# A change to a kernel

A Trainium2 kernel in Tile for eight cores. Each change is traced through the code before it is run; then its result is given, and at the end why.

## The inputs

From the reference program:

~~~python
D_MODEL = 1024
BATCH = 1
SEQ = 1024
DEPTH = 2
CHUNK = 64
Q_BLOCK = 128
HEAD_DIM = 64
N_FOX_HEADS = D_MODEL // HEAD_DIM
FOX_WIDTH = N_FOX_HEADS * HEAD_DIM
N_DIFF_HEADS = D_MODEL // (2 * HEAD_DIM)
DIFF_QK_WIDTH = N_DIFF_HEADS * HEAD_DIM
DIFF_V_DIM = 2 * HEAD_DIM
DIFF_WIDTH = N_DIFF_HEADS * DIFF_V_DIM
N_A_LAYERS = DEPTH // 2
N_B_LAYERS = DEPTH - N_A_LAYERS
NUM_BUCKETS = 32
MAX_DISTANCE = 128
RMS_EPS = 1e-6
NEG_INF = -1e30
kernel_name = "yoco_fox_diffattn_hybrid"
_drawn_inputs = setup_float32
def setup_float32(seed: int = 0) -> dict:
    key = jax.random.key(0)
    ks = jax.random.split(key, 24)
    f32 = jnp.float32
    D = D_MODEL
    a_in_cols = 4 * FOX_WIDTH + N_FOX_HEADS
    b_in_cols = 2 * DIFF_QK_WIDTH + DIFF_WIDTH
    kv_cols = 2 * DIFF_QK_WIDTH + DIFF_WIDTH
    def nrm(k, shape, scale):
        return jax.random.normal(k, shape, f32) * scale
    def gain(k, shape):
        return 1.0 + 0.05 * jax.random.normal(k, shape, f32)
    return {
        "x": jax.random.normal(ks[0], (BATCH, SEQ, D), f32),
        "a_norm": gain(ks[1], (N_A_LAYERS, D)),
        "a_w_in": nrm(ks[2], (N_A_LAYERS, D, a_in_cols), D ** -0.5),
        "a_b_f": jax.random.uniform(ks[3], (N_A_LAYERS, N_FOX_HEADS), f32, 1.0, 4.0),
        "a_q_norm": gain(ks[4], (N_A_LAYERS, HEAD_DIM)),
        "a_k_norm": gain(ks[5], (N_A_LAYERS, HEAD_DIM)),
        "a_w_out": nrm(ks[6], (N_A_LAYERS, FOX_WIDTH, D), FOX_WIDTH ** -0.5),
        "kv_norm": gain(ks[7], (D,)),
        "kv_w": nrm(ks[8], (D, kv_cols), D ** -0.5),
        "kv_k_norm": gain(ks[9], (2, HEAD_DIM)),
        "rel_bias": nrm(ks[10], (NUM_BUCKETS, 2, N_DIFF_HEADS), 0.5),
        "b_norm": gain(ks[11], (N_B_LAYERS, D)),
        "b_w_in": nrm(ks[12], (N_B_LAYERS, D, b_in_cols), D ** -0.5),
        "b_q_norm": gain(ks[13], (N_B_LAYERS, 2, HEAD_DIM)),
        "b_lam_q1": nrm(ks[14], (N_B_LAYERS, HEAD_DIM), 0.1),
        "b_lam_k1": nrm(ks[15], (N_B_LAYERS, HEAD_DIM), 0.1),
        "b_lam_q2": nrm(ks[16], (N_B_LAYERS, HEAD_DIM), 0.1),
        "b_lam_k2": nrm(ks[17], (N_B_LAYERS, HEAD_DIM), 0.1),
        "b_sub_norm": gain(ks[18], (N_B_LAYERS, DIFF_V_DIM)),
        "b_w_out": nrm(ks[19], (N_B_LAYERS, DIFF_WIDTH, D), DIFF_WIDTH ** -0.5),
    }
def setup_float32(seed=0):
    import zlib
    import numpy as np
    out = dict(_drawn_inputs(seed))
    spreads = {}
    factors = {'a_q_norm': 6.064,
     'a_k_norm': 5.214,
     'kv_k_norm': 2.72,
     'b_q_norm': 3.099,
     'b_lam_q1': 8.0,
     'b_sub_norm': 3.406}
    for name, (base, spread) in spreads.items():
        noise = np.random.default_rng([zlib.crc32(name.encode()), seed]).standard_normal(out[name].shape)
        drawn = base * np.exp(spread * noise) if base else spread * noise
        out[name] = __import__('jax').numpy.asarray(drawn.astype(out[name].dtype))
    for name, factor in factors.items():
        out[name] = (out[name] * factor).astype(out[name].dtype)
    return out
def setup_inputs():
    return {k: jnp.asarray(v).astype(jnp.bfloat16) for k, v in setup_float32(0).items()}
~~~

## The kernel

This version passes the check below. Parts that the changes do not touch are left out, as marked.

~~~python
import math
import numpy as np
import ml_dtypes
import concourse.bass as bass
from concourse import mybir
AF = mybir.ActivationFunctionType
ALU = mybir.AluOpType
AX = mybir.AxisListType
F32 = mybir.dt.float32
F16 = mybir.dt.float16
BF = mybir.dt.bfloat16
S = 1024
D = 1024
NCH = 8
NH = 2
EPS = 1e-6
NEG = -1e30
MSC = 64.0
LAMBDA_INIT = 0.8 - 0.6 * math.exp(-0.3)
def input_shard_spec():
    return {"rel_bias": (None, None, ("core_a", "core_b", "hbm"))}
def _bucket(rel):
    n = abs(rel)
    b = 16 if rel > 0 else 0
    if n < 8:
        return b + n
    for v, lo in ((15, 91), (14, 64), (13, 46), (12, 32), (11, 23), (10, 16), (9, 12), (8, 8)):
        if n >= lo:
            return b + v
def _consts():
    p = np.arange(128)
    ident = np.eye(128, dtype=np.float32)
    m1 = np.where(p[None, :] > p[:, None], NEG, 0.0)
    m2 = m1.T
    b1 = np.zeros((128, 64))
    b1[:64] = NEG
    b2 = np.zeros((128, 64))
    b2[64:] = NEG
    ones = np.ones((128, 128))
    blk = np.kron(np.eye(2), np.ones((64, 64)))
    cb = np.concatenate([ident, m1, m2, b1, b2, ones, blk], 1).astype(ml_dtypes.bfloat16)
    tri = (p[:, None] <= p[None, :]).astype(np.float32)
    aug = np.zeros((128, 4))
    for h in range(2):
        aug[64 + 2 * h:66 + 2 * h, h] = MSC
        aug[96 + h, 2 + h] = MSC
    cf = np.concatenate([tri, ones, aug], 1).astype(np.float32)
    oh = np.zeros((32, 768), np.float32)
    for j in range(384):
        oh[_bucket(j - 255), j] += 1
# ... lines 51 to 53 left out
class _Task:
    __slots__ = ("eng", "dur", "fn", "deps", "acq", "rel", "lat", "prio", "start", "end", "users", "idx", "left", "tail", "alt")
    def __init__(self, eng, dur, fn, deps, acq, rel, lat):
        self.eng, self.dur, self.fn, self.lat = eng, dur, fn, lat
        self.deps = [d for d in deps if d is not None]
        self.acq, self.rel = acq, rel
        self.users = []
        self.start = self.end = None
        self.alt = None
class _Plan:
    SLOTS = {"s": 4, "po": 2, "m": 2, "sq": 2, "f": 2, "gt": 2, "e": 2, "P": 6, "ctx": 3, "un": 2}
    TICK = 3413.0
    HOPS = {"PE": 200, "ACT": 175, "DVE": 155}
    PREFER = {}
    def __init__(self):
        self.tasks = []
        self.bonus = 0
    def hop(self, a, b):
        return 0 if a == b else self.HOPS.get(a, 100)
    def add(self, eng, dur, fn, deps=(), acq=(), rel=(), lat=0, alt=None):
        t = _Task(eng, dur, fn, deps, acq, rel, lat)
        t.alt = alt
        t.idx = len(self.tasks)
        kind = ".".join(w for w in fn.__qualname__.split(".")[2:] if w[0] not in "<d")
        t.prio = self.bonus + self.PREFER.get(kind, 0)
        self.tasks.append(t)
        return t
# ... lines 81 to 90 left out
        cols = {}
# ... lines 92 to 145 left out
def kernel(tc, ins, outs):
    nc = tc.nc
    out = outs[0]
    G = [list(range(8))]
    cb_np, cf_np, oh_np = _consts()
    cb_d = nc.inline_tensor(cb_np, name="cb")
    cf_d = nc.inline_tensor(cf_np, name="cf")
# ... lines 153 to 156 left out
    with ExitStack() as es:
        cp = es.enter_context(tc.sbuf_pool(name="cp", bufs=1))
        wk = es.enter_context(tc.sbuf_pool(name="wk", bufs=2))
# ... lines 160 to 164 left out
        dp = es.enter_context(tc.tile_pool(name="dp", bufs=1, space=bass.MemoryType.DRAM))
        def mm(o, l, r, start=True, stop=True):
            nc.tensor.matmul(o, l, r, start=start, stop=stop)
        es.enter_context(tc.manual_schedule())
        U = {}
        own = {}
        for L in "AB":
            for j in range(2):
                U[L, j] = cp.tile([128, NCH, 8, 64], F16, name=f"U{L}{j}")
                own[L, j] = cp.tile([128, NCH, 64], F16, name=f"own{L}{j}")
        recv = {}
        for L in "AB":
            for j in range(2):
                recv[L, j] = cp.tile([128, 8, 64], F16, name=f"recv{L}{j}")
        fin = [cp.tile([64, 8, D], BF, name=f"fin{j}") for j in range(2)]
# ... lines 180 to 182 left out
        gra = cp.tile([8, 128], BF, name="gra")
        nc.scalar.dma_start(out=gra[:], in_=ins["a_norm"][0].rearrange("(c p) -> c p", p=128))
        cbt = cp.tile([128, 768], BF, name="cbt")
        nc.scalar.dma_start(out=cbt[:], in_=cb_d[:, :])
        grow = cp.tile([21, 128], BF, name="grow")
        for r, src in ((16, ins["a_q_norm"]), (17, ins["a_k_norm"])):
# ... lines 189 to 194 left out
        xo = cp.tile([128, D], BF, name="xo")
        xr = ins["x"][0].rearrange("(j r p) d -> j r p d", j=2, p=64)
        for j in range(2):
            nc.sync.dma_start(out=xo[j * 64:(j + 1) * 64, :], in_=xr[j, bass.ds(pid, 1), :, :].rearrange("o p d -> (o p) d"))
        cft = cp.tile([128, 260], F32, name="cft")
        trif, onesf = cft[:, 0:128], cft[:, 128:256]
        idb = cbt[:, 0:128]
        mA1, mA2 = cbt[:, 128:256], cbt[:, 256:384]
        mB1, mB2 = cbt[:, 384:448], cbt[:, 448:512]
        onesb, blkb = cbt[:, 512:640], cbt[:, 640:768]
        wA = cp.tile([128, NCH, 514], BF, name="wA")
# ... lines 206 to 208 left out
        bfb = cp.tile([128, 2], BF, name="bfb")
        nc.sync.dma_start(out=bfb[:], in_=ins["a_b_f"][0:1, bass.ds(pid * 2, 2)].broadcast_to([128, 2]))
        epst = cp.tile([128, 1], F32, name="epst")
        nc.vector.memset(epst[:], EPS)
        onet = cp.tile([128, 1], F32, name="onet")
        nc.vector.memset(onet[:], 1.0)
        id16 = cp.tile([128, 128], F16, name="id16t")
        qa, ka, va = {}, {}, {}
        for L in "AB":
            qa[L] = cp.tile([128, 2, S], F16, name=f"qa{L}")
            ka[L] = cp.tile([128, 2, S], F16, name=f"ka{L}")
        va["A"] = cp.tile([128, 8, 2, 65], F16, name="vaA")
        va["B"] = cp.tile([128, 8, 129], F16, name="vaB")
        sg = {L: cp.tile([128, S], F16, name=f"sg{L}") for L in "AB"}
        pre = cp.tile([128, 8, 2], F32, name="pre")
        nc.vector.memset(pre[:], 0.0)
        dz = cp.tile([128, 512], F16, name="dz")
# ... lines 226 to 230 left out
        def rsqrt(dst, src, scale, tmp):
            nc.scalar.activation(tmp, src, AF.Ln, bias=epst[0:src.shape[0], :], scale=scale)
            nc.scalar.activation(dst, tmp, AF.Exp, scale=-0.5)
        ssx = cp.tile([128, 1], F32, name="ssx")
        dg = cp.tile([128, 128], F16, name="dg")
        sqx = wk.tile([128, D], BF, name="sqx", tag="gt")
        nc.scalar.activation(sqx[:], xo[:], AF.Square, accum_out=ssx[:])
        rx = cp.tile([128, 2], F32, name="rx")
        rsqrt(rx[:, 0:1], ssx[:], 1.0 / D, rx[:, 1:2])
        nc.vector.tensor_copy(id16[:], idb)
        gaf = cp.tile([128, 8], F32, name="gaf")
        pw = psM.tile([128, 512], F32, name="pw", tag="m")
        for k in range(12):
            mm(pw[:], dz[:, 0:128], dz[:])
        pga = psM.tile([128, 8], BF, name="pga", tag="m")
# ... lines 246 to 248 left out
        def bcast(dst, src, **pat):
            s = cc.sems[next(semi)]
            n = cc.remote_dma_broadcast_einops(dst, src, remote_sem=s, **pat)
            return lambda: cc.wait_inc(s, n, acquire=[dst])
        def allgather(L, j, k):
            cs = slice(4 * k, 4 * k + 4)
            return bcast(U[L, j][:, cs, :, :], own[L, j][:, cs, :], repeat="R p k c -> S p k R c")
        pts = [psS.tile([128, 4, 128], F32, name="pt", tag="s") for k in range(2)]
# ... lines 257 to 259 left out
        for j in range(2):
            for k in range(2):
                cs = slice(4 * k, 4 * k + 4)
                nc.vector.tensor_tensor(own["A", j][:, cs, :], pts[k][:, :, j * 64:(j + 1) * 64], gaf[:, cs].unsqueeze(2).broadcast_to([128, 4, 64]), op=ALU.mult)
                waits.append(allgather("A", j, k))
            if j == 0:
                nc.vector.tensor_copy(wA[0:1, 0, 512:513], own["A", 0][0:1, 7, 0:1])
                nc.vector.tensor_copy(cft[0:1, 0:1], own["A", 0][0:1, 7, 0:1])
                nc.sync.dma_start(out=wA[:, :, 512:514], in_=awr[:, :, bass.ds(pid * 2 + 4096, 2)])
                nc.sync.dma_start(out=cft[:], in_=cf_d[:, :])
        nc.vector.tensor_copy(wA[0:1, 0, 128:129], own["A", 1][0:1, 7, 0:1])
        nc.sync.dma_start(out=wA[:, :, 128:256], in_=awr[:, :, bass.ds(pid * 128 + 3 * 1024, 128)])
        xT = cp.tile([128, NCH, 128], BF, name="xT")
        pt = psS.tile([128, NCH, 128], BF, name="ptx", tag="s")
# ... lines 274 to 276 left out
        gf = cp.tile([128, 21], F32, name="gf")
        pg = psM.tile([128, 21], BF, name="pg", tag="m")
        nc.tensor.transpose(pg[:], grow[:], idb[0:21, 0:21])
        nc.vector.tensor_copy(gf[:], pg[:])
        for col, v in ((16, 0.125), (18, 0.125), (20, 1.0 - LAMBDA_INIT)):
            nc.vector.tensor_scalar(gf[:, col:col + 1], gf[:, col:col + 1], v, None, op0=ALU.mult)
        for k in range(8):
            mm(pw[:], dz[:, 0:128], dz[:])
        for wait in waits:
            wait()
        u0 = U["A", 0]
        wo = {"A": cp.tile([128, NCH, D], BF, name="woA"), "B": cp.tile([128, NCH, D], BF, name="woB")}
        wB = cp.tile([128, NCH, 512], F16, name="wB")
# ... lines 290 to 292 left out
        oht = cp.tile([32, 768], BF, name="oht")
        relb = cp.tile([32, 2], BF, name="relb")
        lamv = cp.tile([128, 4, 64], BF, name="lamv")
# ... lines 296 to 299 left out
        nc.vector.tensor_copy(wo["A"][0:1, 0, 0:1], u0[0:1, 0, 0, 0:1])
# ... lines 301 to 310 left out
        PE, ACT, DVE, POOL, SP = "PE", "ACT", "DVE", "POOL", "SP"
        def T(eng, dur, fn, deps=(), acq=(), rel=(), lat=0, alt=None):
            return plan.add(eng, dur, fn, deps, acq, rel, lat, alt)
        def at(t):
            return plan.add("-%d" % len(plan.tasks), 0, lambda: None, lat=t)
        def cols(*ns):
            return sum(max(64, n) for n in ns) * 0.52
        def cA(n, sb=False):
            return (93 if sb else 52) + n * 0.833
        def cD(n):
            return 65 + n * 1.042
        arrive = {("A", 0): [at(0), at(1450)], ("A", 1): [at(3350), at(4850)]}
        loaded = {"wF": at(3500), "cft": at(4300), "gate": at(6500), "woA": at(16600), "small": at(11000), "wB": at(23600), "woB": at(30100)}
        augA = []
        for h in range(2):
            augA.append(T(DVE, 396, lambda h=h: nc.vector.tensor_scalar(qa["A"][64:96, h, :], qa["A"][64:96, h, :], cft[64:96, 256 + h:257 + h], None, op0=ALU.add), [loaded["cft"]]))
            augA.append(T(DVE, 396, lambda h=h: nc.vector.tensor_scalar(ka["A"][96:128, h, :], ka["A"][96:128, h, :], cft[96:128, 258 + h:259 + h], None, op0=ALU.add), [loaded["cft"]]))
        kT, qT, vT, sT, cT = {}, {}, {}, {}, {}
        zf = [cp.tile([128, 4, 2], F32, name=f"zf{j}") for j in range(2)]
        def proj(L, j):
# ... lines 331 to 335 left out
            def wide(lo, dep):
                st = {}
                def part(k):
                    def fn():
                        if k == 0:
                            st["ps"] = psS.tile([128, 512], F32, name="wide", tag="s")
                        for c in range(2 * k, 2 * k + 2):
                            mm(st["ps"][:], w[:, c, lo:lo + 128], u[:, c, :, :].rearrange("p r t -> p (r t)"), start=c == 0, stop=c == NCH - 1)
                    return fn
# ... lines 345 to 348 left out
            def normed(lo, dst, g, dep):
                st, w0, w1 = wide(lo, dep)
                def square():
                    st["sq"] = wk.tile([128, 512], BF, name="sq", tag="sq")
                    nc.scalar.activation(st["sq"][:], st["ps"][:], AF.Square)
                def ones():
                    st["pn"] = psM.tile([128, 512], F32, name="pnq", tag="m")
                    mm(st["pn"][:], blkb, st["sq"][:])
                def ln():
                    st["f"] = wk.tile([128, 512], F32, name="rs", tag="f")
                    nc.scalar.activation(st["f"][:], st["pn"][:], AF.Ln, bias=epst[:], scale=1.0 / 64)
                def ex():
                    nc.scalar.activation(st["f"][:], st["f"][:], AF.Exp, scale=-0.5)
                def unit():
                    st["un"] = wk.tile([128, 512], F16, name="un", tag="un")
                    nc.vector.tensor_tensor(st["un"][:], st["ps"][:], st["f"][:], op=ALU.mult)
                def out(h, eng):
                    hs = slice(h * 64, h * 64 + 64)
                    def fn():
                        d, x, sc = dst[L][0:64, h, js], st["un"][hs, :], gf[hs, g:g + 1]
                        if eng == ACT:
                            nc.scalar.activation(d, x, AF.Copy, scale=sc)
                        else:
                            (nc.vector if eng == DVE else nc.gpsimd).tensor_scalar(d, x, sc, None, op0=ALU.mult)
                    return fn
# ... lines 374 to 386 left out
            for k in range(2):
                st = {}
                def vmm(t, k=k, st=st):
                    def fn():
                        if t == 0:
                            st["pv"] = psM.tile([128, 2, n], F32, name="pv", tag="m")
                        tt = 2 * k + t
                        for c in range(NCH):
                            mm(st["pv"][:, t, :], u[:, c, 2 * tt:2 * tt + 2, :].rearrange("p r t -> p (r t)"), w[:, c, 384:384 + n], start=c == 0, stop=c == NCH - 1)
                    return fn
                def vcp(eng, k=k, st=st):
                    i = j * 4 + 2 * k
                    if L == "A":
                        return lambda: eng(va[L][:, i:i + 2, :, 0:64], st["pv"][:, :, 0:128].rearrange("p t (h d) -> p t h d", h=2))
                    return lambda: eng(va[L][:, i:i + 2, 0:128], st["pv"][:, :, :])
                def zadd(k=k, st=st):
                    nc.vector.tensor_tensor(zf[j][:, 2 * k:2 * k + 2, :], st["pv"][:, :, 128:130], bfb[:].unsqueeze(1).broadcast_to([128, 2, 2]), op=ALU.add)
# ... lines 404 to 412 left out
            def floor(st=st):
                st["gt"] = wk.tile([128, 512], F32, name="gt", tag="gt")
                nc.vector.tensor_scalar(st["gt"][:], st["ps"][:], -60.0, None, op0=ALU.max)
            def e1(st=st):
                st["e"] = wk.tile([128, 512], F32, name="e", tag="e")
                nc.scalar.activation(st["e"][:], st["gt"][:], AF.Exp, scale=-1.0)
            def e2(st=st):
                nc.scalar.activation(st["e"][:], st["e"][:], AF.Ln, bias=onet[:, :])
            def e3(st=st):
                nc.scalar.activation(st["e"][:], st["e"][:], AF.Exp, scale=-1.0)
            def gate(st=st):
                nc.gpsimd.tensor_tensor(sg[L][:, js], st["gt"][:], st["e"][:], op=ALU.mult)
            g0 = T(DVE, cD(512), floor, [w1], acq=["gt"], rel=[(w0, "s")])
# ... lines 426 to 429 left out
        def forget(j, vts):
            st = {}
            def f1():
                st["na"] = cp.tile([128, 4, 2], F32, name=f"na{j}")
                nc.scalar.activation(st["na"][:], zf[j][:], AF.Abs)
                nc.scalar.activation(st["na"][:], st["na"][:], AF.Exp, scale=-1.0)
                nc.scalar.activation(st["na"][:], st["na"][:], AF.Ln, bias=onet[:, :])
            def f2(eng):
                def fn():
                    st["nl"] = cp.tile([128, 4, 2], F32, name=f"nl{j}")
                    eng.scalar_tensor_tensor(st["nl"][:], zf[j][:], 0.0, st["na"][:], op0=ALU.min, op1=ALU.subtract)
                    eng.tensor_scalar(st["nl"][:], st["nl"][:], -1.0, None, op0=ALU.mult)
                    for t in range(4):
                        i = j * 4 + t
                        if i < 7:
                            eng.tensor_tensor(pre[:, i + 1, :], pre[:, i, :], st["nl"][:, t, :], op=ALU.add)
                return fn
            def f3():
                st["pc"] = psM.tile([128, 4, 2], F32, name="pc", tag="m")
                mm(st["pc"][:], trif, st["nl"][:], start=True, stop=False)
                mm(st["pc"][:], onesf, pre[:, j * 4:j * 4 + 4, :], start=False, stop=True)
            def f4():
                hl = st["hl"] = cp.tile([128, 4, 2, 2], F16, name=f"hl{j}")
                nc.vector.tensor_scalar(hl[:, :, :, 0], st["pc"][:], 1.0 / MSC, None, op0=ALU.mult)
                nc.vector.scalar_tensor_tensor(hl[:, :, :, 1], st["pc"][:], 1.0 / MSC, hl[:, :, :, 0], op0=ALU.mult, op1=ALU.subtract)
            def f5():
                st["pr"] = psM.tile([4, 512], F32, name="pr", tag="m")
                for t in range(4):
                    mm(st["pr"][:, t * 128:(t + 1) * 128], st["hl"][:, t, :, :].rearrange("p a b -> p (a b)"), id16[:])
            def f6(h, eng):
                return lambda: eng(ka["A"][64:68, h, j * 512:(j + 1) * 512], st["pr"][:])
# ... lines 461 to 469 left out
        oT = {(L, j): cp.tile([128, 512], F16, name=f"oT{L}{j}") for L in "AB" for j in range(2)}
        msel = cp.tile([128, 16, 2], BF, name="msel")
        mxs = cp.tile([128, 16, 2, 2], F32, name="mxs")
        sub = cp.tile([128, 8, 3], F32, name="sub")
        recip = cp.tile([128, 16, 2], F32, name="recip")
        eT = {}
        def attn(L, i):
            W = (i + 1) * 128
# ... lines 478 to 484 left out
            def s1(h, ck):
                n0, n1 = ck * 512, min(ck * 512 + 512, W)
                adds = []
                if L == "A":
                    if n1 == W:
                        adds.append((i * 128, W, idb, lambda: mA1))
                else:
                    lo = max(i * 128 - 96, n0, 0)
                    if lo < n1:
                        adds.append((lo, n1, id16[:], lambda: T1[h][:, 256 - (W - lo):256 - (W - n1)]))
                    if n1 == W:
                        adds.append((W - 64, W, idb, lambda: mB1))
                def fn():
                    ps = st["s1", h, ck] = psS.tile([128, 512], F32, name="s1", tag="s")
                    mm(ps[:, 0:n1 - n0], qa[L][:, h, qs], ka[L][:, h, n0:n1], start=True, stop=not adds)
                    for k, (lo, hi_, l_, r_) in enumerate(adds):
                        mm(ps[:, lo - n0:hi_ - n0], l_, r_(), start=False, stop=k == len(adds) - 1)
                def red():
                    o = ms[:, h:h + 1] if nck == 1 else mx[:, h, ck:ck + 1]
                    nc.vector.tensor_reduce(out=o, in_=st["s1", h, ck][:, 0:n1 - n0], axis=AX.X, op=ALU.max)
                deps = [qT[L, j][h], kT[L, ck][h]]
                deps += [cT[ck][1 + h], augA[2 * h], augA[2 * h + 1]] if L == "A" else [prepB]
                a = T(PE, cols(n1 - n0, *(x[1] - x[0] for x in adds)), fn, deps, acq=["s"])
                return T(DVE, cD(n1 - n0), red, [a], rel=[(a, "s")])
            red = [s1(h, ck) for h in range(NH) for ck in range(nck)]
            if nck > 1:
                red = [T(DVE, 70, lambda: nc.vector.tensor_tensor(ms, mx[:, :, 0], mx[:, :, 1], op=ALU.max), red)]
            def pmm():
                st["pm"] = psM.tile([2, 128], F32, name="pm", tag="m")
                mm(st["pm"][:], ms, idb)
            def row():
                nc.scalar.activation(qa[L][96:98, :, qs], st["pm"][:].unsqueeze(1).broadcast_to([2, 2, 128]), AF.Copy, scale=-1.0 / MSC)
            p = T(PE, 128, pmm, red, acq=["m"])
            rw = T(ACT, cA(256), row, [p], rel=[(p, "m")])
            def s2(h, ck):
                b0, b1 = ck * 4, min(ck * 4 + 4, i + 1)
                n = (b1 - b0) * 128
                w = []
                for kb in range(b0, b1):
                    w += [128] + ([128] if kb == i or (L == "B" and kb == i - 1) else []) + ([64] if L == "B" and kb == i else [])
                def fn():
                    if h == 0 and ck == 0:
                        st["bank"] = psO.tile([128, 512], F32, name="po")
                        st["po"] = st["bank"][:, 0:260].rearrange("p (h d) -> p h d", h=2)
                    ps = st["s2", h, ck] = psS.tile([128, 512], F32, name="s2", tag="s")
                    for kb in range(b0, b1):
                        o = ps[:, (kb - b0) * 128:(kb - b0 + 1) * 128]
                        ksl = slice(kb * 128, (kb + 1) * 128)
                        near = kb == i or (L == "B" and kb == i - 1)
                        mm(o, ka[L][:, h, ksl], qa[L][:, h, qs], start=True, stop=not near)
                        if near:
                            if L == "A":
                                mm(o, idb, mA2, start=False, stop=True)
                            elif kb == i - 1:
                                mm(o[:, 0:96], id16[:], T2[h][:, 0:96], start=False, stop=True)
                            else:
                                mm(o, id16[:], T2[h][:, 128:256], start=False, stop=False)
                                mm(o[:, 0:64], idb, mB2, start=False, stop=True)
                def ex():
                    st["P", h, ck] = pp.tile([128, 512], BF, name="P")
                    nc.scalar.activation(st["P", h, ck][:, 0:n], st["s2", h, ck][:, 0:n], AF.Exp)
                def pv():
                    for kb in range(b0, b1):
                        v = va[L][:, kb, h, :] if L == "A" else va[L][:, kb, :]
                        mm(st["po"][:, h, 0:dv + 1], st["P", h, ck][:, (kb - b0) * 128:(kb - b0 + 1) * 128], v, start=kb == 0, stop=kb == i)
                a = T(PE, cols(*w), fn, [rw, st.get("sa")], acq=["s", "po"] if not st.get("first") else ["s"])
                if not st.get("first"):
                    st["first"] = a
                e = T(ACT, cA(n), ex, [a, st.get("ex")], acq=["P"], rel=[(a, "s")])
                st["sa"], st["ex"] = a, e
                x = T(PE, cols(dv + 1) * (b1 - b0), pv, [e, vT[L, ck][0], vT[L, ck][1], st.get("pv")], rel=[(e, "P")])
                st["pv"] = x
# ... lines 557 to 559 left out
            def norm_a():
                nc.vector.reciprocal(rv, st["po"][:, :, dv])
                st["og"] = wk3.tile([128, 128], F16, name="og")
                nc.vector.tensor_tensor(st["og"][:].rearrange("p (h d) -> p h d", h=2), st["po"][:, :, 0:64], rv.unsqueeze(2).broadcast_to([128, 2, 64]), op=ALU.mult)
            def norm_b1():
                nc.vector.reciprocal(rv, st["po"][:, :, dv])
                nc.vector.tensor_tensor(rv[:, 1:2], rv[:, 1:2], neglam[:], op=ALU.mult)
                t1 = st["t1"] = wk3.tile([128, 128], F32, name="t1")
                nc.vector.tensor_scalar(t1[:], st["po"][:, 0, 0:128], rv[:, 0:1], None, op0=ALU.mult)
                t2 = st["t2"] = wk3.tile([128, 128], F32, name="t2")
                nc.vector.scalar_tensor_tensor(t2[:], st["po"][:, 1, 0:128], rv[:, 1:2], t1[:], op0=ALU.mult, op1=ALU.add)
                st["og"] = wk3.tile([128, 128], F16, name="og")
            def norm_b2():
                so = sub[:, i, :]
                nc.scalar.activation(st["t1"][:], st["t2"][:], AF.Square, accum_out=so[:, 0:1])
                rsqrt(so[:, 2:3], so[:, 0:1], 1.0 / 128, so[:, 1:2])
            def norm_b3():
                nc.vector.tensor_scalar(st["og"][:], st["t2"][:], sub[:, i, 2:3], None, op0=ALU.mult)
            def tr():
                if L == "A":
                    st["pt"] = st["bank"][:, 400:464].bitcast(F16)
                else:
                    st["pt"] = psM.tile([128, 128], F16, name="pto", tag="m")[:]
                nc.tensor.transpose(st["pt"], st["og"][:], id16[:])
            def ev():
                dst = oT[L, j][:, tq * 128:(tq + 1) * 128]
                if L == "A":
                    nc.vector.tensor_tensor(dst, st["pt"], sg[L][:, qs], op=ALU.mult)
                else:
                    nc.vector.scalar_tensor_tensor(dst, st["pt"], gf[:, 20:21], sg[L][:, qs], op0=ALU.mult, op1=ALU.mult)
# ... lines 590 to 598 left out
        def a2a(L, j):
            st = {}
            def go():
                st["w"] = bcast(recv[L, j][:], oT[L, j][:], rearrange="R e (S c) -> S e R c")
            a = T(POOL, 300, go, [eT[L, i] for i in range(4 * j, 4 * j + 4)], lat=2100)
            rT[L, j] = T(POOL, 60, lambda: st["w"](), [a])
        hT = [cp.tile([128, NCH, 64], F32, name=f"hT{j}") for j in range(2)]
        def outproj(L, j, dst, resid, deps):
            res = []
            prev = None
            for k in range(2):
                st = {}
                for c in range(4):
                    def fn(c=c, k=k, st=st):
                        if c == 0:
                            st["ph"] = psM.tile([128, 4, 64], F32, name="ph", tag="m")
                        for e in range(NCH):
                            mm(st["ph"][:, c, :], wo[L][:, e, (4 * k + c) * 128:(4 * k + c + 1) * 128], recv[L, j][:, e, :], start=e == 0, stop=e == NCH - 1)
                    prev = T(PE, 266, fn, [prev] if prev else [rT[L, j], loaded["wo" + L]], acq=["m"] if c == 0 else ())
                    if c == 0:
                        first = prev
                cs = slice(4 * k, 4 * k + 4)
                res.append(T(DVE, cD(256), lambda cs=cs, st=st: nc.vector.tensor_tensor(dst[:, cs, :], st["ph"][:], resid[:, cs, :], op=ALU.add), [prev] + deps, rel=[(first, "m")]))
            return res
        hD = {}
        def hstage(j):
# ... lines 625 to 627 left out
            def sq(k):
                def fn():
                    if k == 0:
                        st["hs"] = wk.tile([128, NCH, 64], BF, name="hs")
                    cs = slice(4 * k, 4 * k + 4)
                    nc.scalar.activation(st["hs"][:, cs, :], hT[j][:, cs, :], AF.Square)
                return fn
            def ones():
                st["pn"] = psM.tile([128, 64], F32, name="pn", tag="m")
                for c in range(NCH):
                    mm(st["pn"][:], onesb, st["hs"][:, c, :], start=c == 0, stop=c == NCH - 1)
            def rs():
                lh = wk.tile([128, 64], F32, name="lh")
                st["rh"] = wk.tile([128, 64], F32, name="rh")
                rsqrt(st["rh"][:], st["pn"][:], 1.0 / D, lh[:])
            def mul(k):
                cs = slice(4 * k, 4 * k + 4)
                return lambda: nc.vector.tensor_tensor(own["B", j][:, cs, :], hT[j][:, cs, :], st["rh"][:].unsqueeze(1).broadcast_to([128, 4, 64]), op=ALU.mult)
            def go(k):
                def fn():
                    st["w", k] = allgather("B", j, k)
                return fn
# ... lines 650 to 660 left out
        def outstage(j):
            st = {}
            yT = cp.tile([128, NCH, 64], BF, name=f"yT{j}")
            a = outproj("B", j, yT, hT[j], hD[j])
            y = cp.tile([64, D], BF, name=f"y{j}")
            for k in range(2):
                ds = slice(k * 512, k * 512 + 512)
                def tr(k=k):
                    st["py", k] = psM.tile([64, 4, 128], BF, name="py", tag="m")
                    for c in range(4):
                        nc.tensor.transpose(st["py", k][:, c, :], yT[:, 4 * k + c, :], idb)
                def cpy(eng, k=k, ds=ds):
                    return lambda: eng(y[:, ds], st["py", k][:].rearrange("p a b -> p (a b)"))
                def go(k=k, ds=ds):
                    st["w", k] = bcast(fin[j][:, :, ds], y[:, ds], repeat="R p c -> S p R c")
                def wait(k=k):
                    st["w", k]()
                def store(ds=ds):
                    nc.sync.dma_start(out=out[0, j * 512:(j + 1) * 512, ds].rearrange("(r p) d -> p r d", p=64), in_=fin[j][:, :, ds])
                x = T(PE, 290, tr, [a[k]], acq=["m"])
                b = T(DVE, 335, cpy(nc.vector.tensor_copy), [x], rel=[(x, "m")], alt=[(ACT, 478, cpy(nc.scalar.copy))])
                t = T(POOL, 300, go, [b], lat=2950)
                t = T(POOL, 60, wait, [t])
                T(SP, 500, store, [t], lat=3700)
        T1, T2 = {}, {}
        neglam = cp.tile([128, 1], F32, name="neglam")
        for h in range(2):
            T1[h] = cp.tile([128, 256], F16, name=f"T1{h}")
            T2[h] = cp.tile([128, 256], F16, name=f"T2{h}")
        def prep_b():
            fills = []
            for t in (qa["B"], ka["B"]):
                for h in range(2):
                    z = T(POOL, 890, lambda t=t, h=h: nc.gpsimd.memset(t[64:128, h, :], 0.0))
                    if t is ka["B"]:
                        z = T(DVE, 340, lambda t=t, h=h: nc.vector.tensor_scalar(t[96:128, h, :], t[96:128, h, :], cft[96:128, 258 + h:259 + h], None, op0=ALU.add), [z])
                    fills.append(z)
            folds = []
            def fold(eng, c, g0, lo):
                return lambda: eng.tensor_scalar(wB[:, c, lo:lo + 256], wBr[:, c, lo:lo + 256], gf[:, g0 + c:g0 + c + 1], None, op0=ALU.mult)
            for g0, lo in ((8, 256), (0, 0)):
# ... lines 702 to 704 left out
            def rbf():
                st["rb"] = cp.tile([32, 2, 128], BF, name="rb")
                nc.gpsimd.tensor_copy(st["rb"][:], relb[:].unsqueeze(2).broadcast_to([32, 2, 128]))
            r = T(POOL, 400, rbf, [loaded["small"]])
            last = []
            for h in range(2):
                cps = []
                for k in range(2):
                    def pbm(h=h, k=k):
                        st["pb", h, k] = psM.tile([128, 384], F32, name="pb", tag="m")
                        mm(st["pb", h, k][:], st["rb"][:, h, :], oht[:, k * 384:(k + 1) * 384])
                    def pbc(eng, h=h, k=k):
                        def fn():
                            if k == 0:
                                st["vb", h] = wk.tile([128, 768], F16, name="vb")
                            eng(st["vb", h][:, k * 384:(k + 1) * 384], st["pb", h, k][:])
                        return fn
                    a = T(PE, 275, pbm, [r], acq=["m"])
                    cps.append(T(ACT, cA(384), pbc(nc.scalar.copy), [a] + cps, rel=[(a, "m")], alt=[(DVE, cD(384), pbc(nc.vector.tensor_copy))]))
                def scratch(h=h):
                    st["scr", h] = dp.tile([128, 768], F16, name=f"scr{h}")
                    nc.sync.dma_start(out=st["scr", h][:], in_=st["vb", h][:])
                def skewed(h=h):
                    scr = st["scr", h]
                    def skew(off, n):
                        return bass.AP(tensor=scr[:].tensor, offset=scr[:].offset + off, ap=[[767, 128], [1, n]])
                    nc.sync.dma_start(out=T1[h][:], in_=skew(127, 256))
                    nc.sync.dma_start(out=T2[h][:, 0:128], in_=skew(384 + 255, 128))
                    nc.sync.dma_start(out=T2[h][:, 128:256], in_=skew(384 + 127, 128))
                a = T(SP, 400, scratch, cps, lat=2500)
                last.append(T(SP, 1200, skewed, [a], lat=2500))
            def lam1():
                st["pl"] = cp.tile([128, 2, 64], F32, name="pl")
                lv = lamv[:].rearrange("p (a b) d -> p a b d", b=2)
                nc.vector.tensor_tensor(st["pl"][:], lv[:, :, 0, :], lv[:, :, 1, :], op=ALU.mult)
                st["ls"] = cp.tile([128, 2], F32, name="lsum")
                nc.vector.tensor_reduce(out=st["ls"][:], in_=st["pl"][:], axis=AX.X, op=ALU.add)
            def lam2():
                nc.scalar.activation(st["ls"][:], st["ls"][:], AF.Exp)
            def lam3():
                nc.vector.tensor_tensor(neglam[:], st["ls"][:, 1:2], st["ls"][:, 0:1], op=ALU.subtract)
                nc.vector.tensor_scalar(neglam[:], neglam[:], -LAMBDA_INIT, None, op0=ALU.add)
# ... lines 747 to 750 left out
        BONUS = {("A", 0): 40000, ("A", 1): 0, ("B", 0): 10000, ("B", 1): 0}
        prepB, foldB = prep_b()
        for L in "AB":
# ... lines 754 to 763 left out
~~~

## The check

Each version is built for the chip and then run in the instruction-level simulator with its race detector on. The run must end, and the outputs must be finite and agree with the reference within bounds. A version can fail by a data race, a semaphore race, a deadlock, NaN or inf, wrong values, a read of memory that it has not written, or a refusal by the build. The simulator fills memory that was never written with NaN and refuses most reads of bytes that still belong to an earlier tile. Tile gives a tile its slot at its first write; tiles of one tag take their slots in the order in which the code first writes them, while other ready work may be reordered; a deadlock over slots is found when the kernel is built.

## Change 1, to the kernel above

~~~diff
--- before.py
+++ after.py
@@ -31,20 +31,15 @@
     p = np.arange(128)
     ident = np.eye(128, dtype=np.float32)
     m1 = np.where(p[None, :] > p[:, None], NEG, 0.0)
-    m2 = m1.T
-    b1 = np.zeros((128, 64))
-    b1[:64] = NEG
-    b2 = np.zeros((128, 64))
-    b2[64:] = NEG
     ones = np.ones((128, 128))
     blk = np.kron(np.eye(2), np.ones((64, 64)))
-    cb = np.concatenate([ident, m1, m2, b1, b2, ones, blk], 1).astype(ml_dtypes.bfloat16)
-    tri = (p[:, None] <= p[None, :]).astype(np.float32)
     aug = np.zeros((128, 4))
     for h in range(2):
         aug[64 + 2 * h:66 + 2 * h, h] = MSC
         aug[96 + h, 2 + h] = MSC
-    cf = np.concatenate([tri, ones, aug], 1).astype(np.float32)
+    cb = np.concatenate([ident, m1, ones, blk, aug], 1).astype(ml_dtypes.bfloat16)
+    tri = (p[:, None] <= p[None, :]).astype(np.float32)
+    cf = np.concatenate([tri, ones], 1).astype(np.float32)
     oh = np.zeros((32, 768), np.float32)
     for j in range(384):
         oh[_bucket(j - 255), j] += 1
@@ -182,7 +177,7 @@
         semi = iter(range(16))
         gra = cp.tile([8, 128], BF, name="gra")
         nc.scalar.dma_start(out=gra[:], in_=ins["a_norm"][0].rearrange("(c p) -> c p", p=128))
-        cbt = cp.tile([128, 768], BF, name="cbt")
+        cbt = cp.tile([128, 516], BF, name="cbt")
         nc.scalar.dma_start(out=cbt[:], in_=cb_d[:, :])
         grow = cp.tile([21, 128], BF, name="grow")
         for r, src in ((16, ins["a_q_norm"]), (17, ins["a_k_norm"])):
@@ -196,12 +191,10 @@
         xr = ins["x"][0].rearrange("(j r p) d -> j r p d", j=2, p=64)
         for j in range(2):
             nc.sync.dma_start(out=xo[j * 64:(j + 1) * 64, :], in_=xr[j, bass.ds(pid, 1), :, :].rearrange("o p d -> (o p) d"))
-        cft = cp.tile([128, 260], F32, name="cft")
+        cft = cp.tile([128, 256], F32, name="cft")
         trif, onesf = cft[:, 0:128], cft[:, 128:256]
         idb = cbt[:, 0:128]
-        mA1, mA2 = cbt[:, 128:256], cbt[:, 256:384]
-        mB1, mB2 = cbt[:, 384:448], cbt[:, 448:512]
-        onesb, blkb = cbt[:, 512:640], cbt[:, 640:768]
+        onesb, blkb = cbt[:, 256:384], cbt[:, 384:512]
         wA = cp.tile([128, NCH, 514], BF, name="wA")
         awr = ins["a_w_in"][0].rearrange("(c p) e -> p c e", p=128)
         for dst, g in ((256, 1), (0, 0), (384, 2)):
@@ -238,6 +231,8 @@
         rx = cp.tile([128, 2], F32, name="rx")
         rsqrt(rx[:, 0:1], ssx[:], 1.0 / D, rx[:, 1:2])
         nc.vector.tensor_copy(id16[:], idb)
+        augf = cp.tile([128, 4], F32, name="augf")
+        nc.vector.tensor_copy(augf[:], cbt[:, 512:516])
         gaf = cp.tile([128, 8], F32, name="gaf")
         pw = psM.tile([128, 512], F32, name="pw", tag="m")
         for k in range(12):
@@ -275,12 +270,14 @@
             nc.tensor.transpose(pt[:, c, :], xo[:, c * 128:(c + 1) * 128], idb)
         nc.scalar.copy(xT[:], pt[:])
         gf = cp.tile([128, 21], F32, name="gf")
+        for k in range(6):
+            mm(pw[:], dz[:, 0:128], dz[:])
         pg = psM.tile([128, 21], BF, name="pg", tag="m")
         nc.tensor.transpose(pg[:], grow[:], idb[0:21, 0:21])
         nc.vector.tensor_copy(gf[:], pg[:])
         for col, v in ((16, 0.125), (18, 0.125), (20, 1.0 - LAMBDA_INIT)):
             nc.vector.tensor_scalar(gf[:, col:col + 1], gf[:, col:col + 1], v, None, op0=ALU.mult)
-        for k in range(8):
+        for k in range(2):
             mm(pw[:], dz[:, 0:128], dz[:])
         for wait in waits:
             wait()
@@ -319,12 +316,16 @@
             return (93 if sb else 52) + n * 0.833
         def cD(n):
             return 65 + n * 1.042
-        arrive = {("A", 0): [at(0), at(1450)], ("A", 1): [at(3350), at(4850)]}
-        loaded = {"wF": at(3500), "cft": at(4300), "gate": at(6500), "woA": at(16600), "small": at(11000), "wB": at(23600), "woB": at(30100)}
+        arrive = {("A", 0): [at(0), at(1450)], ("A", 1): [at(3050), at(4700)]}
+        loaded = {"wF": at(3250), "cft": at(5100), "gate": at(6550), "woA": at(13500), "small": at(8500), "wB": at(19500), "woB": at(26000)}
         augA = []
         for h in range(2):
-            augA.append(T(DVE, 396, lambda h=h: nc.vector.tensor_scalar(qa["A"][64:96, h, :], qa["A"][64:96, h, :], cft[64:96, 256 + h:257 + h], None, op0=ALU.add), [loaded["cft"]]))
-            augA.append(T(DVE, 396, lambda h=h: nc.vector.tensor_scalar(ka["A"][96:128, h, :], ka["A"][96:128, h, :], cft[96:128, 258 + h:259 + h], None, op0=ALU.add), [loaded["cft"]]))
+            augA.append(T(DVE, 396, lambda h=h: nc.vector.tensor_scalar(qa["A"][64:96, h, :], qa["A"][64:96, h, :], augf[64:96, 0 + h:1 + h], None, op0=ALU.add)))
+            augA.append(T(DVE, 396, lambda h=h: nc.vector.tensor_scalar(ka["A"][96:128, h, :], ka["A"][96:128, h, :], augf[96:128, 2 + h:3 + h], None, op0=ALU.add)))
+        mW = cp.tile([128, 512], BF, name="mW")
+        maskA = T(DVE, 250, lambda: nc.vector.memset(mW[:, 0:384], 0.0))
+        maskA = T(DVE, 100, lambda: nc.vector.tensor_copy(mW[:, 384:512], cbt[:, 128:256]), [maskA])
+        junk = dz[:].bitcast(BF)
         kT, qT, vT, sT, cT = {}, {}, {}, {}, {}
         zf = [cp.tile([128, 4, 2], F32, name=f"zf{j}") for j in range(2)]
         def proj(L, j):
@@ -437,8 +438,8 @@
             def f2(eng):
                 def fn():
                     st["nl"] = cp.tile([128, 4, 2], F32, name=f"nl{j}")
-                    eng.scalar_tensor_tensor(st["nl"][:], zf[j][:], 0.0, st["na"][:], op0=ALU.min, op1=ALU.subtract)
-                    eng.tensor_scalar(st["nl"][:], st["nl"][:], -1.0, None, op0=ALU.mult)
+                    eng.tensor_scalar(st["nl"][:], zf[j][:], 0.0, None, op0=ALU.min)
+                    eng.tensor_tensor(st["nl"][:], st["na"][:], st["nl"][:], op=ALU.subtract)
                     for t in range(4):
                         i = j * 4 + t
                         if i < 7:
@@ -484,27 +485,23 @@
             st = {}
             def s1(h, ck):
                 n0, n1 = ck * 512, min(ck * 512 + 512, W)
-                adds = []
                 if L == "A":
-                    if n1 == W:
-                        adds.append((i * 128, W, idb, lambda: mA1))
+                    bias = lambda: mW[:, 512 - (n1 - n0):512] if n1 == W else None
                 else:
-                    lo = max(i * 128 - 96, n0, 0)
-                    if lo < n1:
-                        adds.append((lo, n1, id16[:], lambda: T1[h][:, 256 - (W - lo):256 - (W - n1)]))
-                    if n1 == W:
-                        adds.append((W - 64, W, idb, lambda: mB1))
+                    bias = lambda: T1[h][:, 640 - (W - n0):640 - (W - n1)] if W - n1 < 256 else None
                 def fn():
                     ps = st["s1", h, ck] = psS.tile([128, 512], F32, name="s1", tag="s")
-                    mm(ps[:, 0:n1 - n0], qa[L][:, h, qs], ka[L][:, h, n0:n1], start=True, stop=not adds)
-                    for k, (lo, hi_, l_, r_) in enumerate(adds):
-                        mm(ps[:, lo - n0:hi_ - n0], l_, r_(), start=False, stop=k == len(adds) - 1)
+                    mm(ps[:, 0:n1 - n0], qa[L][:, h, qs], ka[L][:, h, n0:n1])
                 def red():
                     o = ms[:, h:h + 1] if nck == 1 else mx[:, h, ck:ck + 1]
-                    nc.vector.tensor_reduce(out=o, in_=st["s1", h, ck][:, 0:n1 - n0], axis=AX.X, op=ALU.max)
+                    x, b = st["s1", h, ck][:, 0:n1 - n0], bias()
+                    if b is None:
+                        nc.vector.tensor_reduce(out=o, in_=x, axis=AX.X, op=ALU.max)
+                    else:
+                        nc.vector.tensor_tensor_reduce(junk[:, 0:n1 - n0], x, b, 1.0, -3.0e38, ALU.add, ALU.max, o)
                 deps = [qT[L, j][h], kT[L, ck][h]]
-                deps += [cT[ck][1 + h], augA[2 * h], augA[2 * h + 1]] if L == "A" else [prepB]
-                a = T(PE, cols(n1 - n0, *(x[1] - x[0] for x in adds)), fn, deps, acq=["s"])
+                deps += [cT[ck][1 + h], augA[2 * h], augA[2 * h + 1], maskA] if L == "A" else [prepB]
+                a = T(PE, cols(n1 - n0), fn, deps, acq=["s"])
                 return T(DVE, cD(n1 - n0), red, [a], rel=[(a, "s")])
             red = [s1(h, ck) for h in range(NH) for ck in range(nck)]
             if nck > 1:
@@ -521,7 +518,7 @@
                 n = (b1 - b0) * 128
                 w = []
                 for kb in range(b0, b1):
-                    w += [128] + ([128] if kb == i or (L == "B" and kb == i - 1) else []) + ([64] if L == "B" and kb == i else [])
+                    w += [128] + ([128 if kb == i else 96] if L == "B" and kb >= i - 1 else [])
                 def fn():
                     if h == 0 and ck == 0:
                         st["bank"] = psO.tile([128, 512], F32, name="po")
@@ -530,21 +527,24 @@
                     for kb in range(b0, b1):
                         o = ps[:, (kb - b0) * 128:(kb - b0 + 1) * 128]
                         ksl = slice(kb * 128, (kb + 1) * 128)
-                        near = kb == i or (L == "B" and kb == i - 1)
+                        near = L == "B" and kb >= i - 1
                         mm(o, ka[L][:, h, ksl], qa[L][:, h, qs], start=True, stop=not near)
                         if near:
-                            if L == "A":
-                                mm(o, idb, mA2, start=False, stop=True)
-                            elif kb == i - 1:
+                            if kb == i - 1:
                                 mm(o[:, 0:96], id16[:], T2[h][:, 0:96], start=False, stop=True)
                             else:
-                                mm(o, id16[:], T2[h][:, 128:256], start=False, stop=False)
-                                mm(o[:, 0:64], idb, mB2, start=False, stop=True)
+                                mm(o, id16[:], T2[h][:, 128:256], start=False, stop=True)
                 def ex():
                     st["P", h, ck] = pp.tile([128, 512], BF, name="P")
                     nc.scalar.activation(st["P", h, ck][:, 0:n], st["s2", h, ck][:, 0:n], AF.Exp)
-                def pv():
-                    for kb in range(b0, b1):
+                def mask():
+                    d = st["P", h, ck][:, n - 128:n]
+                    if L == "A":
+                        nc.gpsimd.affine_select(d, d, [[1, 128]], ALU.is_ge, 0.0, base=0, channel_multiplier=-1)
+                    else:
+                        nc.gpsimd.memset(d[64:128, 0:64], 0.0)
+                def pv(lo, hi):
+                    for kb in range(lo, hi):
                         v = va[L][:, kb, h, :] if L == "A" else va[L][:, kb, :]
                         mm(st["po"][:, h, 0:dv + 1], st["P", h, ck][:, (kb - b0) * 128:(kb - b0 + 1) * 128], v, start=kb == 0, stop=kb == i)
                 a = T(PE, cols(*w), fn, [rw, st.get("sa")], acq=["s", "po"] if not st.get("first") else ["s"])
@@ -552,8 +552,14 @@
                     st["first"] = a
                 e = T(ACT, cA(n), ex, [a, st.get("ex")], acq=["P"], rel=[(a, "s")])
                 st["sa"], st["ex"] = a, e
-                x = T(PE, cols(dv + 1) * (b1 - b0), pv, [e, vT[L, ck][0], vT[L, ck][1], st.get("pv")], rel=[(e, "P")])
-                st["pv"] = x
+                vd = [vT[L, ck][0], vT[L, ck][1]]
+                if b1 <= i:
+                    st["pv"] = T(PE, cols(dv + 1) * (b1 - b0), lambda: pv(b0, b1), [e, st.get("pv")] + vd, rel=[(e, "P")])
+                    return
+                m = T(POOL, 250 if L == "A" else 120, mask, [e])
+                if b0 < i:
+                    st["pv"] = T(PE, cols(dv + 1) * (i - b0), lambda: pv(b0, i), [e, st.get("pv")] + vd)
+                st["pv"] = T(PE, cols(dv + 1), lambda: pv(i, b1), [m, st.get("pv")] + vd, rel=[(e, "P")])
             for h in range(NH):
                 for ck in range(nck):
                     s2(h, ck)
@@ -602,6 +608,7 @@
                 st["w"] = bcast(recv[L, j][:], oT[L, j][:], rearrange="R e (S c) -> S e R c")
             a = T(POOL, 300, go, [eT[L, i] for i in range(4 * j, 4 * j + 4)], lat=2100)
             rT[L, j] = T(POOL, 60, lambda: st["w"](), [a])
+        hs = cp.tile([128, NCH, 64], BF, name="hs")
         hT = [cp.tile([128, NCH, 64], F32, name=f"hT{j}") for j in range(2)]
         def outproj(L, j, dst, resid, deps):
             res = []
@@ -628,7 +635,7 @@
             def sq(k):
                 def fn():
                     if k == 0:
-                        st["hs"] = wk.tile([128, NCH, 64], BF, name="hs")
+                        st["hs"] = hs
                     cs = slice(4 * k, 4 * k + 4)
                     nc.scalar.activation(st["hs"][:, cs, :], hT[j][:, cs, :], AF.Square)
                 return fn
@@ -685,7 +692,7 @@
         T1, T2 = {}, {}
         neglam = cp.tile([128, 1], F32, name="neglam")
         for h in range(2):
-            T1[h] = cp.tile([128, 256], F16, name=f"T1{h}")
+            T1[h] = cp.tile([128, 640], F32, name=f"T1{h}")
             T2[h] = cp.tile([128, 256], F16, name=f"T2{h}")
         def prep_b():
             fills = []
@@ -693,7 +700,7 @@
                 for h in range(2):
                     z = T(POOL, 890, lambda t=t, h=h: nc.gpsimd.memset(t[64:128, h, :], 0.0))
                     if t is ka["B"]:
-                        z = T(DVE, 340, lambda t=t, h=h: nc.vector.tensor_scalar(t[96:128, h, :], t[96:128, h, :], cft[96:128, 258 + h:259 + h], None, op0=ALU.add), [z])
+                        z = T(DVE, 340, lambda t=t, h=h: nc.vector.tensor_scalar(t[96:128, h, :], t[96:128, h, :], augf[96:128, 2 + h:3 + h], None, op0=ALU.add), [z])
                     fills.append(z)
             folds = []
             def fold(eng, c, g0, lo):
@@ -707,7 +714,10 @@
                 nc.gpsimd.tensor_copy(st["rb"][:], relb[:].unsqueeze(2).broadcast_to([32, 2, 128]))
             r = T(POOL, 400, rbf, [loaded["small"]])
             last = []
+            vbs = [cp.tile([128, 384], F16 if k else F32, name=f"vb{k}") for k in range(2)]
+            a = None
             for h in range(2):
+                before = a
                 cps = []
                 for k in range(2):
                     def pbm(h=h, k=k):
@@ -715,24 +725,29 @@
                         mm(st["pb", h, k][:], st["rb"][:, h, :], oht[:, k * 384:(k + 1) * 384])
                     def pbc(eng, h=h, k=k):
                         def fn():
-                            if k == 0:
-                                st["vb", h] = wk.tile([128, 768], F16, name="vb")
-                            eng(st["vb", h][:, k * 384:(k + 1) * 384], st["pb", h, k][:])
+                            st["vb", h, k] = vbs[k]
+                            eng(st["vb", h, k][:], st["pb", h, k][:])
                         return fn
                     a = T(PE, 275, pbm, [r], acq=["m"])
-                    cps.append(T(ACT, cA(384), pbc(nc.scalar.copy), [a] + cps, rel=[(a, "m")], alt=[(DVE, cD(384), pbc(nc.vector.tensor_copy))]))
+                    cps.append(T(ACT, cA(384), pbc(nc.scalar.copy), [a, before] + cps, rel=[(a, "m")], alt=[(DVE, cD(384), pbc(nc.vector.tensor_copy))]))
                 def scratch(h=h):
-                    st["scr", h] = dp.tile([128, 768], F16, name=f"scr{h}")
-                    nc.sync.dma_start(out=st["scr", h][:], in_=st["vb", h][:])
+                    for k in range(2):
+                        st["scr", h, k] = dp.tile([128, 384], F16 if k else F32, name=f"scr{h}{k}")
+                        nc.sync.dma_start(out=st["scr", h, k][:], in_=st["vb", h, k][:])
                 def skewed(h=h):
-                    scr = st["scr", h]
-                    def skew(off, n):
-                        return bass.AP(tensor=scr[:].tensor, offset=scr[:].offset + off, ap=[[767, 128], [1, n]])
-                    nc.sync.dma_start(out=T1[h][:], in_=skew(127, 256))
-                    nc.sync.dma_start(out=T2[h][:, 0:128], in_=skew(384 + 255, 128))
-                    nc.sync.dma_start(out=T2[h][:, 128:256], in_=skew(384 + 127, 128))
-                a = T(SP, 400, scratch, cps, lat=2500)
-                last.append(T(SP, 1200, skewed, [a], lat=2500))
+                    def skew(k, off, n):
+                        scr = st["scr", h, k]
+                        return bass.AP(tensor=scr[:].tensor, offset=scr[:].offset + off, ap=[[383, 128], [1, n]])
+                    nc.sync.dma_start(out=T1[h][:, 384:640], in_=skew(0, 127, 256))
+                    nc.sync.dma_start(out=T2[h][:, 0:128], in_=skew(1, 255, 128))
+                    nc.sync.dma_start(out=T2[h][:, 128:256], in_=skew(1, 127, 128))
+                def chunk(h=h):
+                    nc.gpsimd.memset(T1[h][0:64, 576:640], NEG)
+                fills.append(T(POOL, 400, lambda h=h: nc.gpsimd.memset(T1[h][:, 0:384], 0.0)))
+                a = sc = T(SP, 600, scratch, cps, lat=2500)
+                a = T(SP, 1200, skewed, [a], lat=2500)
+                last.append(T(POOL, 120, chunk, [a]))
+                a = sc
             def lam1():
                 st["pl"] = cp.tile([128, 2, 64], F32, name="pl")
                 lv = lamv[:].rearrange("p (a b) d -> p a b d", b=2)
~~~

### Trace

1. Hunks in diff order.
- `_consts`: drops `m2`, `b1`, `b2`; `cb` becomes ident, m1, ones, blk, aug; `cf` becomes tri, ones.
- `cbt` 768→516 columns, `cft` 260→256; `onesb`, `blkb` move.
- New `augf` [128,4] F32, copied from `cbt`.
- Warm-up matmuls on `pw` move: 6 before `pg`, 2 after.
- `arrive`/`loaded` numbers change; `augA` reads `augf`; new `mW` [128,512] BF; `junk` is a BF view of `dz`.
- `f2`: new op pair for the log forget gate.
- `s1`: the bias matmuls go; `tensor_tensor_reduce` adds the bias and takes the max.
- `s2`: mask matmuls go; a Pool `mask` zeroes part of `P` after `ex`; `pv` is split.
- `hs` becomes one `cp` tile.
- `T1` becomes [128,640] F32, `vbs` are two fixed tiles, scratch is split by `k`, and `chunk` writes NEG.

2. Widths. `cb` is 128+128+128+128+4 = 516, matching `cbt`. `onesb` 256:384 and `blkb` 384:512 match the order, and aug sits at 512:516. `cf` is 256, matching `cft`. No printed line still uses `mA2`, `mB1` or `mB2`. In the left-out parts this cannot be seen.

3. `augf`: is it written before its first read? `tensor_copy(augf[:], cbt[:, 512:516])` precedes the plan in code, after the load of `cbt`. The value 64 is exact in bf16. `qa["A"][64:96]` goes with `augf[64:96]` and `ka[96:128]` with `augf[96:128]`, so the start quadrants agree. Dropping `loaded["cft"]` is right because `cft` is no longer read there.

4. `pw`: does moving the dummies create a slot cycle? Before, `pw` was used after `pg` was first written; it still is, with two matmuls. Its last use is unchanged in position relative to `pg`, so slot life does not lengthen.

5. `f2`. Old: -(min(z,0) - na) = na - min(z,0). New: `nl` = min(z,0), then `nl` = na - nl. Equal, elementwise in place, SBUF only.

6. `s1` slices. A, i=0: n0=0, n1=W=128, `mW[:, 384:512]`, the triangle. A, i=5: ck 0 has n1=512≠768, so None and plain reduce; ck 1 has 256 columns, `mW[:, 256:512]`: 128 zeros, then the triangle. A, i=7: ck 1 takes all 512. B, i=4 (W=640): ck 0 gives `T1[:, 0:512]`, ck 1 gives `T1[:, 512:640]`. B, i=5 (W=768): ck 0 has W-n1=256, not below 256, so None. B, i=7, ck 1: 128:640. No slice is negative.
One operand is in PSUM and the other in SBUF; the Trainium skill's PSUM page forbids two tensor inputs from PSUM, which does not happen. The accumulator is a max into bf16 `ms` or F32 `mx`, with no summing.

7. `junk` overwrites `dz`. Could later dummies read bad fp16? The largest magnitude stored is about 1e30 in bf16, bits near 0xF149; as fp16 the exponent field is 28, finite. The dummy result in `pw` is not read in printed lines. The accesses are to a tracked tile.

8. T1/T2 skew. Row 384, step 383: element p*383+127+n is row p, column 127+n-p. For n≤255 the columns run from 0 (p=127,n=0) to 382 (p=0,n=255). T2 with 255: 128..382; with 127: 0..254. In bounds. `T1` 384:640 is loaded, 0:384 is memset, and `chunk` masks rows 0:64, columns 576:640, which equals old `mB1`. T1 only feeds the stabilising maximum. The list `fills` is consumed in left-out lines of prep_b.

9. `vbs` reuse. For h=1, `before` is h=0's `sc`, because `a = sc` ends the loop body; both copies carry it. So the h=1 copy follows the h=0 scratch store in plan order and Tile adds the wait. Closed by `[a, before] + cps`.

10. `hs` shared by both `hstage` calls. Could `sq` of j=1 be emitted between `sq` and `ones` of j=0? j=1 needs the exchange of rows 4..7, while j=0 needs rows 0..3 and has bonus 40000 in A. It is possible only if the plan delays `ones` of j=0 by the whole second half; parts of hstage are left out. Unlikely.

11. Space. T1 adds 4096 B, mW 1024; hs saves 1024, vb 768, cbt 504. The net growth is near 3.8 KB; the total cannot be formed from printed lines.

12. `pv` split. i=0: b1=1>0, mask, then pv(0,1) with start and stop. i=4: ck 0 has b1=4≤4 and returns with pv(0,4); ck 1 has b0=i, so only pv(4,5). i=7: ck 1 does pv(4,7), then pv(7,8). The chain through `st["pv"]` keeps h=0's group closed before h=1's `start`, so the shared bank is safe. The last piece depends on `m` and alone releases `P`.

13. `mask` direction. `P` has keys on partitions and queries on columns. The affine value is q - k, kept where ≥0: causal. For B, keys 64:128 with queries 0:64 are zeroed, as `b2` did. GpSimd touches SBUF only.

14. What does `ex` now see? Before, `mm(o, idb, mA2...)` put -1e30 on future keys, so Exp gave 0. Now Exp runs on unmasked scores minus a maximum that `mW` takes over past keys only. Can the exponent overflow?
Scale: `a_q_norm` about 6.064, `a_k_norm` about 5.214, times 0.125 on q. Normalised q·k over 64 dimensions has standard deviation near 8, so a score has 6.064*5.214*8/8 ≈ 31.6.
Query 0 of block 0: the maximum is its own score, typically within ±32. Its 127 future keys reach about 2.6*31.6 ≈ 82. The forget term for future keys is positive, c_q - c_k growing with distance, adding from a few units to tens.

15. So the exponent for such rows is near 82 plus the gate term, minus a self score of spread 32. fp32 exp overflows at 88.7. Over 16 heads and the early queries, exceeding it is practically certain. `nc.scalar.activation(st["P", h, ck][:, 0:n], ..., AF.Exp)` then writes +inf into bf16 `P`, whose range is that of fp32. No clamp is printed between `s2` and `ex`; `floor` clamps only the gate.

16. Does the inf reach an output? `affine_select` replaces the future entries by 0.0, and the final `pv` waits for `m`; kept entries have exponent about ≤0. As a select it removes the inf, so outputs would be finite. The inf nevertheless stands in an instruction's result on the way. B is milder: 2.72*3.099 gives a spread near 8.4, so 88 is not reached.

17. Weighing. The indexing, masks and orderings close where printed. `hs` is a remote risk, and SBUF space is not decidable. The strongest finding is step 15: infinity in `P` for layer A, on every schedule, as soon as block 0 is exponentiated. The remaining doubt is whether a transient infinity that the select erases is counted; if it is not, the version should pass. The forecast is an inf on the way.

Verdict before the run: it produces NaN or inf (chance of passing: 40 in 100).

### Result

The version produced NaN or inf.

~~~text
concourse.bass_interp.WorkerFailure: Worker process crashed during simulation: 1 (exit code 1), 2 (exit code 1), 3 (exit code 1), 4 (exit code 1), 5 (exit code 1), 6 (exit code 1), 7 (exit code 1), 8 (exit code 1)
Worker 1 raised bass_rust.NonfiniteError: dt.float32@s2_704_set:[[512, 128], [1, 256]]_acted has 1 nonfinite elements, 0.0030517578125%
(The other workers' errors are in this exception's `raised`, and on stderr.)
~~~

## Trying a fix

Steps 14 and 15 name the fault. `s2` with `[1, 256]` is a chunk where `n` is 256, block 1 or second chunk of block 5; 0.00305% is 1 element of 128 x 256, overflowed by Exp. A repair must bound the diagonal scores before `ex`.

~~~diff
--- before.py
+++ after.py
@@ -535,4 +535,7 @@
                             else:
                                 mm(o, id16[:], T2[h][:, 128:256], start=False, stop=True)
+                def cap():
+                    d = st["s2", h, ck][:, n - 128:n]
+                    nc.vector.tensor_scalar(d, d, 80.0, None, op0=ALU.min)
                 def ex():
                     st["P", h, ck] = pp.tile([128, 512], BF, name="P")
@@ -551,5 +554,6 @@
                 if not st.get("first"):
                     st["first"] = a
-                e = T(ACT, cA(n), ex, [a, st.get("ex")], acq=["P"], rel=[(a, "s")])
+                z = T(DVE, cD(128), cap, [a]) if b1 > i else a
+                e = T(ACT, cA(n), ex, [z, st.get("ex")], acq=["P"], rel=[(a, "s")])
                 st["sa"], st["ex"] = a, e
                 vd = [vT[L, ck][0], vT[L, ck][1]]
~~~

Exp of at most 80 is about 5.5e34, finite in fp32 and bf16, and `mask` still replaces it by 0.0. Kept scores lie near or below 0, so 80 never alters them. No tile is added, and the PSUM group is closed before `cap` writes. The added DVE tasks reorder the plan, and a fault in `hs`, `mask` or layer B could have been hidden so far, but these look sound. Chance of passing: 84 in 100.

The patched version passed the check.

The run confirms that capping the diagonal scores before `ex` is enough for the check; the patched version was not run on a chip. The patch cures the fault and keeps the Pool mask and the split `pv`. It gives up a direct step from the score matmuls to Exp in every chunk that holds the diagonal block. The cap in layer B was not tested alone. A mask matmul in `s2` before Exp is another place to mend; for layer A it would take back that part of the change.

## Why change 1 failed

The rule is that a nonfinite activation result ends the run, even where a later instruction erases it; it comes from the message. Before the change, `mm(o, idb, mA2, start=False, stop=True)` protected these lines: a future key had about -1e30 in its score, so its exponential was 0 whatever the maximum left out.

On a chip the select would replace the infinity with 0.0 before `pv(i, b1)`, which waits for `m`; only the checker objects (not run).

The trace in hindsight. The forecast was right, by the right cause. Steps 14 and 15 decided it. Step 17's "as soon as block 0 is exponentiated", drawn from step 15, is not borne out: block 0 has `n` = 128, and the instruction reported is wider; whether block 0 had already run on that core is not printed. Step 17's open doubt is settled: a transient infinity counts. Step 16's claim that B stays below 88 is an estimate that no run tested, since the patched version caps B as well. Steps 2, 7 and 8 leaned on left-out uses. Step 11's sum is false: its own figures give 4096 + 1024 - 1024 - 768 - 504 = 2824 B, not 3.8 KB. The patched version keeps the shared `hs` of step 10 and the larger `T1` of step 11, and it passed.

To carry over. When a mask moves from before an exp to after it, check whether the subtracted maximum still covers the masked entries; if it does not, see whether the largest masked exponent can overflow, and cap it or mask before the exp where it can, since this check rejects an infinity even where a later select erases it.
